# A change to a kernel

A Trainium2 kernel in raw Bass for eight cores. Each change is traced through the code before it is run; then its result is given, and at the end why.

## The inputs

From the reference program:

~~~python
D_MODEL = 1024
BATCH = 1
SEQ = 1024
DEPTH = 1
N_MEM = 256
MEM_HEADS = 4
MEM_HEAD_DIM = D_MODEL // MEM_HEADS
HEAD_DIM = 64
SWA_HEADS = D_MODEL // HEAD_DIM
SWA_KV_HEADS = 4
WINDOW = 128
BLOCK = 128
REL_BUCKETS = 32
REL_MAX_DIST = 128
CONV_WIDTH = D_MODEL
CONV_K = 3
D_FF = 2816
EPS = 1e-6
NEG_INF = -1e30
POS_PAD = 1 << 30
Q_WIDTH = SWA_HEADS * HEAD_DIM
KV_WIDTH = SWA_KV_HEADS * HEAD_DIM
IN_WIDTHS = (Q_WIDTH, KV_WIDTH, KV_WIDTH, CONV_WIDTH, CONV_WIDTH, CONV_WIDTH, D_MODEL, D_MODEL)
IN_WIDTH = Q_WIDTH + 2 * KV_WIDTH + 3 * CONV_WIDTH + 2 * D_MODEL
kernel_name = "hybrid_gated_swa_shortconv_macaron"
_drawn_inputs = setup_inputs
def setup_inputs(seed: int = 0) -> dict:
    key = jax.random.key(seed)
    ks = jax.random.split(key, 24)
    f32 = jnp.float32
    def dense(k, shape, fan_in):
        return jax.random.normal(k, shape, f32) * (fan_in ** -0.5)
    def gain(k, shape):
        return 1.0 + 0.05 * jax.random.normal(k, shape, f32)
    L = DEPTH
    x = jax.random.normal(ks[0], (BATCH, SEQ, D_MODEL), f32)
    mem = jax.random.normal(ks[1], (BATCH, N_MEM, D_MODEL), f32)
    offsets = jax.random.randint(ks[2], (BATCH, 1), 0, 1024, dtype=jnp.int32)
    positions = offsets + jnp.arange(SEQ, dtype=jnp.int32)[None, :]
    return {
        "x": x,
        "mem": mem,
        "positions": positions,
        "rel_bias": 0.5 * jax.random.normal(ks[3], (REL_BUCKETS, SWA_HEADS), f32),
        "ffn1_norm": gain(ks[4], (L, D_MODEL)),
        "ffn1_w_gu": dense(ks[5], (L, D_MODEL, 2 * D_FF), D_MODEL),
        "ffn1_w_down": dense(ks[6], (L, D_FF, D_MODEL), D_FF),
        "mix_norm": gain(ks[7], (L, D_MODEL)),
        "w_in": dense(ks[8], (L, D_MODEL, IN_WIDTH), D_MODEL),
        "sinks": 0.5 * jax.random.normal(ks[9], (L, SWA_HEADS), f32),
        "conv_w": dense(ks[10], (L, CONV_K, CONV_WIDTH), CONV_K),
        "w_out": dense(ks[11], (L, D_MODEL, D_MODEL), D_MODEL),
        "xattn_norm": gain(ks[12], (L, D_MODEL)),
        "mem_norm": gain(ks[13], (L, D_MODEL)),
        "xattn_wq": dense(ks[14], (L, D_MODEL, D_MODEL), D_MODEL),
        "xattn_wkv": dense(ks[15], (L, D_MODEL, 2 * D_MODEL), D_MODEL),
        "xattn_wo": dense(ks[16], (L, D_MODEL, D_MODEL), D_MODEL),
        "ffn2_norm": gain(ks[17], (L, D_MODEL)),
        "ffn2_w_gu": dense(ks[18], (L, D_MODEL, 2 * D_FF), D_MODEL),
        "ffn2_w_down": dense(ks[19], (L, D_FF, D_MODEL), D_FF),
        "final_norm": gain(ks[20], (D_MODEL,)),
    }
def setup_inputs(seed=0):
    import zlib
    import numpy as np
    out = dict(_drawn_inputs(seed))
    spreads = {}
    factors = {'sinks': 8.0, 'xattn_norm': 8.0, 'mem_norm': 8.0, 'ffn2_norm': 3.254}
    for name, (base, spread) in spreads.items():
        noise = np.random.default_rng([zlib.crc32(name.encode()), seed]).standard_normal(out[name].shape)
        drawn = base * np.exp(spread * noise) if base else spread * noise
        out[name] = __import__('jax').numpy.asarray(drawn.astype(out[name].dtype))
    for name, factor in factors.items():
        out[name] = (out[name] * factor).astype(out[name].dtype)
    return out
~~~

## The kernel

This version passes the check below. Parts that the changes do not touch are left out, as marked.

~~~python
from contextlib import ExitStack
import numpy as np
import concourse.bass as bass
from concourse import mybir
F32, F32R, BF16, I32 = mybir.dt.float32, mybir.dt.float32r, mybir.dt.bfloat16, mybir.dt.int32
ALU, ACT, AX = mybir.AluOpType, mybir.ActivationFunctionType, mybir.AxisListType
CORES = 8
P = 128
D, S, F, M = 1024, 1024, 2816, 256
HALF = 512
DT, MT = D // P, M // P
HEADS, KVH, HD = 16, 4, 64
GROUP = HEADS // KVH
PAIRS = HEADS // 2
MEM_HEADS, MHD = 4, 256
BUCKETS, MAX_DIST, WINDOW = 32, 128, 128
EPS, MASKED = 1e-6, 1e30
POS_PAD, POS_HIGH = 1 << 30, 1 << 16
KEYS = 2 * P
TAPS = 3
CONV_TOK = P + TAPS - 1
BLOCK = 1024
FC = 256
CHUNKS = F // FC
BIAS_ROUNDS = 8
# ... lines 26 to 32 stand in the diff
            yield ("gu", n, c), 4
            if c >= 2:
                yield ("down", n, c - 2), 2
        yield ("down", n, CHUNKS - 2), 2
        yield ("down", n, CHUNKS - 1), 2
    yield from ffn(0)
    for j in range(3):
        yield ("mk", j), 1
    yield ("kv",), 4
    for c in range(2):
        yield ("q", c), 4
    for i in range(DT):
        yield ("cu", i), 2
    for name in ("b0", "b1", "ga0", "gc0", "ga1", "gc1"):
        yield (name,), 4
    for j in range(3, 6):
        yield ("mk", j), 1
    for c in range(2):
        yield ("wo", c), 4
    for j in range(6, 8):
        yield ("mk", j), 1
    for c in range(2):
        yield ("xq", c), 4
    for c in range(2):
        yield ("mv", c), 4
    for c in range(2):
        yield ("xo", c), 4
    yield from ffn(1)
FIRST, END = {}, {}
BLOCKS = 0
for _step, _n in stream():
    FIRST[_step] = BLOCKS
# ... lines 65 to 71 stand in the diff
SCORE_SLOT = (1, 2, 4, 5, 7, 8, 10, 11)
TURN_SLOT = tuple(s + 2 for s in SCORE_SLOT)
VALUE_SLOT = tuple(s + 3 for s in SCORE_SLOT)
CONV_TURN_SLOT = 14
GATES = ("b0", "b1", "ga0", "gc0", "ga1", "gc1")
GATE_BANK = {name: 4 + n % 3 for n, name in enumerate(GATES)}
MK_BANK = (6, 7, 6, 7, 6, 7, 6, 7)
GAIN_MEM = 4
AHEAD_PAIRS = [FIRST[("down", 1, c)] // 2 for c in (1, 4, 7)]
AHEAD_AT = [FIRST[("mv", 0)] + n for n in (10, 14, 18)]
RING = [m for m in range(BLOCKS // 2) if m not in AHEAD_PAIRS]
def slot_end(i):
    return END[("cu", i)] if i < DT else FIRST[("b0",)] + 2 * (i - DT + 1)
MEM_AFTER = FIRST[("gu", 0, MEM_AT - 2)]
def hs(h):
# ... lines 87 to 93 stand in the diff
        def sem(name):
            return ctx.enter_context(nc.semaphore(name))
        def overlay(*groups):
            size = lambda g: sum(int(np.prod(s[1:])) * (2 if d == BF16 else 4) for _, s, d in g)
            found, biggest = [], max(groups, key=size)
            for g in groups:
                if g is not biggest:
                    with ExitStack() as inner:
                        found += [inner.enter_context(nc.sbuf_tensor(*t)) for t in g]
            found += [ctx.enter_context(nc.sbuf_tensor(*t)) for t in biggest]
            byname = {t.name: t for t in found}
            return [byname[n] for g in groups for n, _, _ in g]
        raw = sb("raw", [P, RAW, BLOCK])
        wsp = sb("wsp", [P, SPLIT, 2, BLOCK], F32R)
        xs = sb("xs", [P, 2, D])
        hT = sb("hT", [P, 2, DT, 2 * P], F32R)
        memhT, gfin, result = overlay([("memhT", [P, 2, DT, M], F32R)],
                                      [("gfin", [P, D], F32), ("result", [P, D], F32)])
        kmT, ipos, ihigh, ilow, fhigh, flow, dhigh, dlow, wrap, mask = overlay(
            [("kmT", [P, 2, DT, M], F32R)],
# ... lines 114 to 117 left out
        (sil, act, actT, early, memx, memtok, hot, inrange,
         qtok, att, qT, pt, kz, vv, cv, ktok, gc, rbc, cuw, cuv, ahead_pad, ahead) = overlay(
            [("sil", [P, 2, 2, FC], F32), ("act", [P, 2, 2, FC], F32), ("actT", [P, 2, 2, 2 * FC], F32R),
             ("early", [P, DT, 2 * P], F32), ("memx", [P, DT, M], F32), ("memtok", [P, MT, D], F32),
             ("hot", [P, KPR, P], F32R), ("inrange", [P, KPR * P], F32)],
            [("qtok", [P, D], F32), ("att", [P, 2, HALF], F32), ("qT", [P, 2, DT, P], F32R),
             ("pt", [P, 2, 2, 4 * P], F32R),
             ("kz", [P, 2, 2, 2, KEYS], F32R), ("vv", [P, 2, 2, KVH * HD], F32R), ("cv", [P, DT, P], F32),
             ("ktok", [P, 2, KVH * HD], F32), ("gc", [P, HALF], F32),
             ("rbc", [P, 2 * P], F32), ("cuw", [P, 2, 2, CONV_TOK], F32), ("cuv", [P, 2, CONV_TOK], F32)],
            [("ahead_pad", [P, 2 * D + 2 * DT * P + 16 * P], F32), ("ahead", [P, 2 * len(AHEAD_PAIRS), BLOCK], F32)])
        junk = sb("junk", [P, D], BF16)
        held = sb("held", [P, CONST_COLS])
        ident = sb("ident", [P, P])
        ones = sb("ones", [P, P])
# ... lines 133 to 136 left out
        rstd = sb("rstd", [P, 6, 2])
        qscale = sb("qscale", [P, 2])
        nmx = sb("nmx", [P, HEADS])
        rsum = sb("rsum", [P, HEADS])
        rden = sb("rden", [P, HEADS])
        cnmx = sb("cnmx", [P, MEM_HEADS])
        crsum = sb("crsum", [P, MEM_HEADS])
        crden = sb("crden", [P, MEM_HEADS])
        bank = [ctx.enter_context(nc.psum_tensor(f"bank{n}", [P, HALF], F32))[:, :] for n in range(8)]
        rel_dram = nc.dram_tensor("rel_dram", (KEYS, P), F32)
# ... lines 147 to 159 stand in the diff
        made_consts, eps_made, tab_ready = sem("made_consts"), sem("eps_made"), sem("tab_ready")
        tab_high = sem("tab_high")
        rooted, rstd_made = sem("rooted"), sem("rstd_made")
        squared = sem("squared")
        qscale_made = sem("qscale_made")
        diag_made, rbc_mm, rbc_made = sem("diag_made"), sem("rbc_mm"), sem("rbc_made")
        h_high, h_low = sem("h_high"), sem("h_low")
        x_added, x_turned = sem("x_added"), sem("x_turned")
        silu_done, act_made, act_turned = sem("silu_done"), sem("act_made"), sem("act_turned")
        actT_high, actT_low, half_summed = sem("actT_high"), sem("actT_low"), sem("half_summed")
# ... lines 170 to 196 left out
        rep = early[:, :, :].rearrange("p (a b) t -> p a (b t)", a=2)
# ... lines 198 to 205 left out
        def come(n):
            if n // 2 in AHEAD_PAIRS:
                return ahead[:, 2 * AHEAD_PAIRS.index(n // 2) + n % 2, :]
            return raw[:, (2 * RING.index(n // 2) + n % 2) % RAW, :]
# ... lines 210 to 212 left out
            return (0, 1) if f == 0 else (1,)
        def per_tile(f, c, i):
            return 2 * c + i + 1 if f == 0 else 2 * CHUNKS + c + 1
        def chunk(f, c):
            return CHUNKS * f + c + 1
        def gu_bank(f, c, i):
            if f == 0:
                return bank[i] if c == 1 else bank[4 + i]
            return bank[6 + c % 2]
        def acc_bank(f, i, half):
# ... lines 223 to 228 stand in the diff
        def channel(norm, kt):
            return DT * norm + kt + 1
        def values_of(s):
            return (bank[7][:, :].rearrange("p (j g part d) -> p part j g d", j=2, g=2, part=2),
                    att[:, s // 2, :].rearrange("p (g j d) -> p j g d", g=2, j=GROUP)[:, s % 2 * 2:s % 2 * 2 + 2])
        def cu_bank(n):
            return bank[(6, 4, 5)[n % 3]]
        def x_bank(p):
            return bank[(4, 5, 2, 3)[p]]
        def tok_cols(norm):
            return slice(0, 2 * P) if norm < 2 else slice(P, 2 * P)
        block = ctx.enter_context(nc.Block())
        @block.sync
        def _(sp):
            def fetch(k):
                if k >= RAW // 2:
                    sp.wait_ge(*lows(2 * RING[k - RAW // 2] + 1))
                slot = 2 * k % RAW
                sp.dma_start(raw[:, slot:slot + 2, :].rearrange("p a n -> p (a n)"), weights[RING[k], :, :]
                             ).then_inc(raw_in[k % (RAW // 2)], 16)
            def fetch_ahead(k):
                sp.wait_ge(block_done, END[("mk", 5)])
                sp.dma_start(ahead[:, 2 * k:2 * k + 2, :].rearrange("p a n -> p (a n)"), weights[AHEAD_PAIRS[k], :, :]
                             ).then_inc(ahead_in[k], 16)
            def distances(r):
                if r == 0:
                    sp.wait_ge(rel_out, 16)
                    sp.wait_ge(h_low, DT)
                if r >= 2:
                    sp.wait_ge(hot_made, r - 1)
                for g in range(4):
# ... lines 260 to 273 stand in the diff
            for k, m in list(enumerate(RING))[HALVED // 2:]:
                if m == FIRST[("gu", 0, 3)] // 2:
                    sp.wait_ge(rel_made, 1)
                    sp.dma_start(bass.AP(rel_dram, 0, [[P, P], [P * P, 2], [1, P]]),
                                 dhigh[:, 0:2 * P].rearrange("p (a q) -> p a q", a=2)).then_inc(rel_out, 16)
# ... lines 279 to 286 stand in the diff
                    sp.wait_ge(block_done, END[("mv", 1)])
                    sp.dma_start(gfin[:, :], bass.AP(final_gain.tensor, 0, [[0, P], [1, D]])).then_inc(gfin_in, 16)
            sp.wait_ge(scaled_out[0], 1)
            sp.dma_start(out[:, hs(0)], result[:, hs(0)]).then_inc(out_done, 16)
            sp.wait_ge(out_done, 32)
        @block.gpsimd
        def _(pool):
            pool.memset(ident[:, :], 0.0).then_inc(made_consts, 1)
            pool.memset(ones[:, :], 1.0).then_inc(made_consts, 1)
            pool.wait_ge(made_consts, 2)
            pool.affine_select(out=ident[:, :], in_=ident[:, :], compare_op=ALU.not_equal, fill=1.0,
                               base=0, pattern=[[-1, P]], channel_multiplier=1).then_inc(made_consts, 1)
            pool.wait_ge(high_made, 2)
            pool.dma_start(ipos[:, :], places).then_inc(pos_in, 16)
            pool.wait_ge(high_made, MEM_AFTER)
            pool.dma_start(memtok[:, :, :], mem).then_inc(mem_in, 16)
            pool.dma_start(memx[:, :, :], memT).then_inc(mem_in, 16)
            pool.wait_ge(const_in, 16)
# ... lines 305 to 310 left out
            for i in range(DT):
# ... lines 312 to 327 left out
            pool.wait_ge(gfin_in, 16)
            pool.wait_ge(x_added, ADDED[3] + 1)
            pool.tensor_tensor(result[:, hs(0)], xs[:, 1, hs(0)], gfin[:, hs(0)], ALU.mult).then_inc(gained[0], 1)
        @block.tensor
        def _(pe):
# ... lines 333 to 336 left out
            def parts(n, a, b):
                return [wsp[:, n % SPLIT, part, a:b] for part in range(2)]
            def both(src, kt, cols):
                return [src[:, part, kt, cols] for part in range(2)]
            def rows(step, blocks, outs, tokens, source, norm=None):
                for b in blocks:
                    n = FIRST[step] + b
                    if n >= HALVED:
                        pe.wait_ge(*lows(n))
                    for k in range(2):
                        kt = 2 * b + k
                        if n < HALVED:
                            pe.wait_ge(*((half_low, n + 1), lows(n))[k])
                        if norm is not None:
                            pe.wait_ge(h_low, channel(norm, kt))
                        for o, cols in zip(outs, tokens):
                            ins = three(o, both(source, kt, cols), parts(n, k * HALF, (k + 1) * HALF),
                                        kt == 0, kt == DT - 1)
                    ins.then_inc(block_done, 1)
            def columns(n, o, source, cols):
                pe.wait_ge(*lows(n))
                for kt in range(DT):
                    ins = three(o, parts(n, kt * P, (kt + 1) * P), both(source, kt, cols), kt == 0, kt == DT - 1)
                ins.then_inc(block_done, 1)
            def conv_columns(n, o):
                pe.wait_ge(*lows(FIRST[("cu", 0)] + n))
                conv_tokens = slice(2 * P - CONV_TOK, 2 * P)
                for kt in range(DT):
                    w_high, w_low = parts(FIRST[("cu", 0)] + n, kt * P, (kt + 1) * P)
# ... lines 366 to 371 stand in the diff
                    pe.wait_ge(act_made, per_tile(f, c - 1 - (c == 2), 1))
# ... lines 373 to 378 stand in the diff
                        after_first_block()
            def turn_act(f, c):
                tiles = tiles_of(f)
                W = len(tiles) * P
                pe.wait_ge(act_made, per_tile(f, c, len(tiles) - 1))
                if c >= 1:
                    pe.wait_ge(actT_low, chunk(f, c) - 1)
                if f == 0 and c == MEM_AT:
                    pe.wait_ge(rbc_made, 1)
                for k in range(2):
                    for i in range(len(tiles)):
                        ins = pe.transpose(turn_bank(f)[:, k * W + i * P:k * W + (i + 1) * P],
                                           act[:, c % 2, i, k * P:(k + 1) * P], ident[:, :])
                ins.then_inc(act_turned, 1)
            def down(f, c):
                tiles = tiles_of(f)
                W = len(tiles) * P
                pe.wait_ge(actT_low, chunk(f, c))
                def product(k, half):
                    n = FIRST[("down", f, c)] + k
                    pe.wait_ge(*lows(n))
                    for i in range(len(tiles)):
                        ins = three(acc_bank(f, i, half),
                                    [actT[:, c % 2, part, k * W + i * P:k * W + (i + 1) * P] for part in range(2)],
                                    parts(n, half * HALF, (half + 1) * HALF), c == 0 and k == 0,
                                    c == CHUNKS - 1 and k == 1)
                    return ins
# ... lines 406 to 414 left out
            def bias_round(r, s):
# ... lines 416 to 420 left out
                for k in range(KPR // 2):
                    ins = pe.matmul(bank[7][:, k * 8 * HEADS:(k + 1) * 8 * HEADS], hot[:, s * KPR // 2 + k, :],
                                    tabs[:, :, :].rearrange("p a n -> p (a n)"), start=True, stop=True)
                ins.then_inc(bias_mm, 1)
            def spread(use, o):
                pe.wait_ge(diag_made, 2 * use + 2)
                for t in range(2):
                    ins = pe.matmul(o[:, tok(t)], ones[:, :], diag[:, t, :], start=True, stop=True)
                ins.then_inc(rbc_mm, 1)
            def turn_x(stage, p, o):
                tiles = (0, 1) if stage == 1 else (1,)
                W = len(tiles) * P
                for k in range(2):
                    for i, t in enumerate(tiles):
                        kt = 2 * p + k
                        ins = pe.transpose(o[:, k * W + i * P:k * W + (i + 1) * P], xs[:, t, kt * P:(kt + 1) * P],
                                           ident[:, :])
                ins.then_inc(x_turned, 1)
            def memory_keys(j):
                if j >= 2:
                    pe.wait_ge(mk_low, j - 1)
                columns(FIRST[("mk", j)], bank[MK_BANK[j]][:, 0:M], memhT, slice(0, M))
# ... lines 443 to 450 stand in the diff
                    if with_bias:
                        bias_round(c - 3, 0)
                    if c >= 2:
                        down(f, c - 2)
                    if with_bias:
                        bias_round(c - 3, 1)
                    if f == 0 and c == MEM_AT:
                        pe.wait_ge(actT_low, chunk(0, c - 1))
                        spread(0, turn_bank(0))
                turn_act(f, CHUNKS - 1)
                down(f, CHUNKS - 2)
# ... lines 462 to 468 stand in the diff
            for p in range(4):
                pe.wait_ge(x_added, ADDED[1] - 2 + 2 * (p // 2))
                if p >= 2:
                    pe.wait_ge(h_low, channel(1, 2 * (p - 2) + 1))
                turn_x(1, p, bank[4 + p % 2])
                if p == 1:
                    pe.wait_ge(bias_made, 2 * BIAS_ROUNDS)
                    memory_keys(1)
            memory_keys(2)
            rows(("kv",), range(4), [bank[0], bank[1]], [tok(0), tok(1)], hT, norm=1)
# ... lines 479 to 482 left out
            for pr in range(2):
                for t in range(2):
                    ins = pe.transpose(bank[4][:, pr * KEYS + t * P:pr * KEYS + (t + 1) * P],
                                       ktok[:, t, pr * P:(pr + 1) * P], ident[:, :])
            ins.then_inc(k_turned, 1)
            rows(("q", 1), range(4), [bank[3]], [tok(1)], hT)
            def turn_q(c, o):
                pe.wait_ge(q_made, c + 1)
                for k in range(4):
                    ins = pe.transpose(o[:, k * P:(k + 1) * P], qtok[:, (4 * c + k) * P:(4 * c + k + 1) * P], ident[:, :])
                ins.then_inc(q_turned, 1)
            turn_q(0, bank[5])
            def scores(j):
# ... lines 496 to 503 left out
                three(bank[j % 2][:, :], both(qT, j, slice(0, P)),
                      [kz[:, part, j // 4, :, :].rearrange("p g k -> p (g k)") for part in range(2)],
                      True, True).then_inc(qk_done, 1)
            def turn_weights(j):
# ... lines 508 to 510 left out
                for g in range(2):
                    for t in range(2):
                        ins = pe.transpose(bank[2 + j % 2][:, (2 * g + t) * P:(2 * g + t + 1) * P],
                                           bias[:, pair_head(j, g), tok(t)], ident[:, :])
                ins.then_inc(p_turned, 1)
            def values(j):
# ... lines 517 to 519 left out
                elif j % 2 == 0:
                    pe.wait_ge(values_summed, j // 2)
                for g in range(2):
                    kvh = pair_head(j, g) // GROUP
                    at = (2 * (j % 2) + g) * 2 * HD
                    for t in range(2):
                        p_high, p_low = (pt[:, j % 2, part, (2 * g + t) * P:(2 * g + t + 1) * P] for part in range(2))
                        v_cols = slice(kvh * HD, (kvh + 1) * HD)
                        pe.matmul(bank[7][:, at:at + 2 * HD], p_high, vv[:, :, t, v_cols], start=t == 0, stop=False)
                        ins = pe.matmul(bank[7][:, at:at + HD], p_low, vv[:, 0, t, v_cols], start=False, stop=t == 1)
                ins.then_inc(pv_done, 1)
            for i in range(SLOTS):
                if i < DT:
                    for n in (2 * i, 2 * i + 1):
                        if n == 0:
                            pe.wait_ge(mk_low, 3)
                        elif n == 1:
                            pe.wait_ge(kz_low, 2)
                        elif n == 2:
# ... lines 539 to 542 left out
                else:
                    name, blocks = GATES[(i - DT) // 2], range(2 * (i % 2), 2 * (i % 2) + 2)
                    gate = (i - DT) // 2
                    if i % 2 == 0 and gate < 3:
                        pe.wait_ge(cu_summed, 2 * DT - 2 + gate)
                    elif i % 2 == 0:
# ... lines 549 to 553 left out
                if i in SCORE_SLOT:
                    scores(SCORE_SLOT.index(i))
                if i in TURN_SLOT:
                    turn_weights(TURN_SLOT.index(i))
                if i in VALUE_SLOT:
                    values(VALUE_SLOT.index(i))
                if i == CONV_TURN_SLOT:
                    pe.wait_ge(scored, PAIRS)
                    for e in range(2):
                        pe.wait_ge(conv_made, 4 * e + 4)
                        for k in range(4):
                            ins = pe.transpose(bank[e][:, k * P:(k + 1) * P], cv[:, 4 * e + k, :], ident[:, :])
                        ins.then_inc(conv_turned, 1)
            def turn_merged(e):
                pe.wait_ge(merged, e + 1)
                for k in range(4):
                    ins = pe.transpose(bank[2 + e][:, k * P:(k + 1) * P], att[:, e, k * P:(k + 1) * P], ident[:, :])
                ins.then_inc(m_turned, 1)
# ... lines 572 to 579 left out
            for c in range(2):
                n0 = FIRST[("wo", c)]
                pe.wait_ge(bconv, 2)
                for b in range(4):
                    if c == 0 and b % 2 == 0:
                        pe.wait_ge(mT_low, b // 2 + 1)
                    rows(("wo", c), (b,), [bank[c]], [slice(0, P)], qT)
# ... lines 587 to 594 left out
            def turn_xq(c):
                pe.wait_ge(xq_made, c + 1)
                for k in range(4):
                    ins = pe.transpose(bank[2 + c][:, k * P:(k + 1) * P], qtok[:, (4 * c + k) * P:(4 * c + k + 1) * P],
                                       ident[:, :])
                ins.then_inc(xq_turned, 1)
            def cross_scores(pr):
# ... lines 602 to 604 left out
                for h in (2 * pr, 2 * pr + 1):
                    for k in range(2):
                        ins = three(bank[pr][:, h % 2 * M:(h % 2 + 1) * M], both(qT, 2 * h + k, slice(0, P)),
                                    both(kmT, 2 * h + k, slice(0, M)), k == 0, k == 1)
                ins.then_inc(xqk_done, 1)
            def turn_cross(pr):
                for h in (2 * pr, 2 * pr + 1):
                    pe.wait_ge(xnormed, h + 1)
                    for m in range(MT):
                        at = (h % 2 * MT + m) * P
                        ins = pe.transpose(bank[2 + pr][:, at:at + P], sx[:, h, m * P:(m + 1) * P], ident[:, :])
                ins.then_inc(xp_turned, 1)
            def cross_values(pr):
                pe.wait_ge(xpt_low, pr + 1)
                pe.wait_ge(mv_low, 2 * pr + 2)
                for h in (2 * pr, 2 * pr + 1):
                    for d in range(2):
                        at = (h % 2 * 2 + d) * P
                        for m in range(MT):
                            ins = three(bank[6 + pr][:, at:at + P],
                                        [vm[:, part, m, (2 * h + d) * P:(2 * h + d + 1) * P] for part in range(2)],
                                        [px[:, pr, part, (h % 2 * MT + m) * P:(h % 2 * MT + m + 1) * P]
                                         for part in range(2)], m == 0, m == 1)
                ins.then_inc(xpv_done, 1)
            turn_xq(0)
            v_rows = lambda c, blocks: rows(("mv", c), blocks, [bank[6 - 2 * c], bank[7 - 2 * c]],
                                            [slice(0, P), slice(P, 2 * P)], memhT)
# ... lines 632 to 637 left out
            pe.wait_ge(h_low, channel(2, DT - 1))
# ... lines 639 to 650 left out
            for c in range(2):
                for b in range(4):
# ... lines 653 to 657 left out
                    rows(("xo", c), (b,), [bank[c]], [slice(0, P)], hT)
            ffn(1, lambda: turn_half(1))
        @block.scalar
        def _(e):
            emitted = 0
            def keep(upto):
                nonlocal emitted
                for n in range(emitted, min(upto, BLOCKS)):
                    if n // 2 in AHEAD_PAIRS:
                        e.wait_ge(ahead_in[AHEAD_PAIRS.index(n // 2)], 16)
                    else:
                        turn, slot = divmod(RING.index(n // 2), RAW // 2)
                        e.wait_ge(raw_in[slot], 16 * (turn + (2 * slot >= HALVED)))
# ... lines 671 to 677 left out
            def high(norm, kt, source):
                e.activation(hT[:, 0, kt, tok_cols(norm)], source, ACT.Copy, scale=gn[:, norm, kt:kt + 1]
                             ).then_inc(h_high, 1)
# ... lines 681 to 688 left out
                             bias=epst[:, 0:1], scale=1.0 / D).then_inc(rooted, 1)
            def high_turned(stage, p, o):
                W = 2 * P if stage == 1 else P
                e.wait_ge(x_turned, 4 * (stage - 1) + p + 1)
                for k in range(2):
                    high(stage, 2 * p + k, o[:, k * W:(k + 1) * W])
            def mk_evac(j):
                after(END[("mk", j)])
                e.activation(kmT[:, 0, j, :], bank[MK_BANK[j]][:, 0:M], ACT.Copy).then_inc(mk_high, 1)
            e.dma_start(held[:, :], consts).then_inc(const_in, 16)
# ... lines 699 to 717 stand in the diff
                def actT_high_of(c):
                    e.wait_ge(act_turned, chunk(f, c))
                    e.activation(actT[:, c % 2, 0, 0:len(tiles) * 2 * P], turn_bank(f)[:, 0:len(tiles) * 2 * P], ACT.Copy
                                 ).then_inc(actT_high, 1)
                for c in range(CHUNKS):
                    after(END[("gu", f, c)])
                    if c == 0:
                        e.wait_ge(rstd_made, 1 if f == 0 else 5)
                    for i, t in enumerate(tiles):
                        e.activation(sil[:, c % 2, i, :], gu_bank(f, c, i)[:, 0:FC], ACT.Silu,
# ... lines 728 to 730 left out
                    if f == 0 and c == MEM_AT:
                        e.wait_ge(mem_in, 32)
                        square_root((0, 1), 4, memtok, 2)
                    if f == 0 and c == MEM_AT + 2:
                        e.wait_ge(mem_scaled, DT)
# ... lines 736 to 748 left out
            square_root((0, 1), 1, xs, 4)
# ... lines 750 to 769 left out
            for g in range(2):
                own = slice(g * HD, (g + 1) * HD)
# ... lines 772 to 775 left out
            def exponents(j):
                e.wait_ge(maxed, j + 1)
                for g in range(2):
                    h = pair_head(j, g)
                    ins = e.activation(bias[:, h, :], bias[:, h, :], ACT.Exp, bias=nmx[:, h:h + 1],
                                       accum_out=rsum[:, h:h + 1])
                ins.then_inc(exp_done, 1)
# ... lines 783 to 803 left out
            for i in range(SLOTS):
                if i < DT:
                    after(slot_end(i) - 1)
                    conv_high(2 * i)
                if i - 1 in VALUE_SLOT[1::2]:
                    value_high(VALUE_SLOT[1::2].index(i - 1))
                keep(slot_end(i) + SPLIT - 2)
                if i - 1 in SCORE_SLOT:
                    exponents(SCORE_SLOT.index(i - 1))
                after(slot_end(i))
                if i < DT:
# ... lines 815 to 817 left out
                if i in TURN_SLOT:
                    pt_high_of(TURN_SLOT.index(i))
                if 1 <= i <= DT:
# ... lines 821 to 823 left out
                if i >= DT and i % 2 == 1:
                    gate_evac(GATES[(i - DT) // 2])
# ... lines 826 to 841 left out
            square_root((1,), 2, xs, 6)
# ... lines 843 to 884 left out
            square_root((1,), 3, xs, 7)
            ffn(1)
            for half in range(2):
                e.wait_ge(x_added, ADDED[3] + half + 1)
                e.wait_ge(squared, 8 + half)
                e.activation(junk[:, hs(half)], xs[:, 1, hs(half)], ACT.Square, accum_out=ss[:, half:half + 1]
# ... lines 891 to 900 left out
        def _(e):
# ... lines 902 to 912 left out
            def low(norm, kt, source):
                e.wait_ge(h_high, channel(norm, kt))
                cols = tok_cols(norm)
                e.scalar_tensor_tensor(out=hT[:, 1, kt, cols], in0=source, scalar=gn[:, norm, kt:kt + 1],
                                       in1=hT[:, 0, kt, cols].bitcast(F32), op0=ALU.mult, op1=ALU.subtract
                                       ).then_inc(h_low, 1)
            def reciprocal(row, tiles, n):
                e.wait_ge(rooted, n)
                part = rstd[:, row, tiles[0]:tiles[-1] + 1]
                e.reciprocal(part, part).then_inc(rstd_made, 1)
                e.wait_ge(rstd_made, n)
            def diagonal(row):
                for t in range(2):
                    e.tensor_scalar(diag[:, t, :], ident[:, :], rstd[:, row, t:t + 1], 1.0, ALU.mult, ALU.mult
                                    ).then_inc(diag_made, 1)
            def low_turned(stage, p, o):
                W = 2 * P if stage == 1 else P
                e.wait_ge(h_high, channel(stage, 2 * p + 1))
                for k in range(2):
                    low(stage, 2 * p + k, o[:, k * W:(k + 1) * W])
            def minus(dst, source, high):
                return e.tensor_tensor(dst, source, high.bitcast(F32), ALU.subtract)
            def add_residual(stage, half, scale):
                tiles = (0, 1) if stage == 0 else (1,)
                for i, t in enumerate(tiles):
                    e.scalar_tensor_tensor(out=xs[:, t, hs(half)], in0=residual_bank(stage, i, half)[:, :], scalar=scale,
                                           in1=xs[:, t, hs(half)], op0=ALU.mult, op1=ALU.add).then_inc(x_added, 1)
            def mk_evac(j):
                keep(END[("mk", j)] + SPLIT - 2)
# ... lines 942 to 953 stand in the diff
                steps = 0
                def step(*made):
                    nonlocal steps
                    for ins in made:
                        ins.then_inc(pos_step, 1)
                    steps += len(made)
                    e.wait_ge(pos_step, steps)
                e.wait_ge(pos_in, 16)
                step(e.tensor_scalar(ihigh[:, :], ipos[:, :], 16, None, ALU.arith_shift_right),
                     e.tensor_scalar(ilow[:, :], ipos[:, :], POS_HIGH - 1, None, ALU.bitwise_and))
# ... lines 964 to 982 left out
            def one_hot(r):
                e.wait_ge(rep_in[r % 2], 64 * (r // 2 + 1))
                if r == 0:
                    e.wait_ge(const_in, 16)
# ... lines 987 to 993 left out
            def bias_evac(r, s):
                n, keys = KPR // 2, slice(r * KPR + s * KPR // 2, r * KPR + (s + 1) * KPR // 2)
# ... lines 996 to 999 left out
                parts = bank[7][:, :].rearrange("p (k part g h) -> p part k g h", k=n, part=2, g=4)
# ... lines 1001 to 1006 left out
            def memory_apply():
# ... lines 1008 to 1010 left out
                for kt in range(DT):
                    if kt in (3, 6):
                        keep(END[("down", 0, MEM_AT - 2)] + SPLIT - 2 + kt // 3)
                    e.scalar_tensor_tensor(out=memx[:, kt, :], in0=memx[:, kt, :], scalar=gn[:, GAIN_MEM, kt:kt + 1],
                                           in1=dlow[:, 0:M], op0=ALU.mult, op1=ALU.mult).then_inc(mem_scaled, 1)
            def ffn(f):
                tiles = tiles_of(f)
                def actT_low_of(c):
                    e.wait_ge(actT_high, chunk(f, c))
                    W = len(tiles) * 2 * P
# ... lines 1021 to 1039 left out
                    if f == 0 and c == MEM_AT + 2:
                        e.wait_ge(memh_high, 1)
                        minus(memhT[:, 1, :, :].rearrange("p a m -> p (a m)"),
                              memx[:, :, :].rearrange("p a m -> p (a m)"),
                              memhT[:, 0, :, :].rearrange("p a m -> p (a m)")).then_inc(memh_low, 1)
                    if f == 0 and 2 <= c < 2 + BIAS_ROUNDS:
                        one_hot(c - 2)
                keep(END[("down", f, CHUNKS - 3)] + SPLIT - 2)
                if f == 0:
                    bias_evac(BIAS_ROUNDS - 1, 1)
# ... lines 1050 to 1056 stand in the diff
            e.wait_ge(half_summed, 1)
            add_residual(0, 0, 0.5)
            e.wait_ge(block_done, END[("down", 0, CHUNKS - 1)])
            add_residual(0, 1, 0.5)
            mk_evac(0)
            low_turned(1, 0, bank[4])
            low_turned(1, 1, bank[5])
            mk_evac(1)
            low_turned(1, 2, bank[4])
            low_turned(1, 3, bank[5])
            reciprocal(1, (0, 1), 3)
# ... lines 1068 to 1079 left out
            for g in range(2):
                own = slice(g * HD, (g + 1) * HD)
# ... lines 1082 to 1090 left out
            def score(j):
                h0, h1 = pair_head(j, 0), pair_head(j, 1)
                heads = slice(h0, h1 + 1, h1 - h0)
# ... lines 1094 to 1136 left out
            for i in range(SLOTS):
                if i < DT:
# ... lines 1139 to 1141 left out
                if i < DT:
# ... lines 1143 to 1145 left out
                if i in SCORE_SLOT:
                    score(SCORE_SLOT.index(i))
                if i in TURN_SLOT:
                    j = TURN_SLOT.index(i)
                    e.wait_ge(pt_high, j + 1)
                    minus(pt[:, j % 2, 1, :], bank[2 + j % 2][:, :], pt[:, j % 2, 0, :]).then_inc(pt_low, 1)
                if 1 <= i <= DT:
                    conv_taps(i - 1)
                if i - 1 in VALUE_SLOT[1::2]:
                    value_sum(VALUE_SLOT[1::2].index(i - 1))
# ... lines 1156 to 1228 left out
            e.wait_ge(gfin_in, 16)
            e.wait_ge(x_added, ADDED[3] + 2)
            e.tensor_tensor(result[:, hs(1)], xs[:, 1, hs(1)], gfin[:, hs(1)], ALU.mult).then_inc(gained[1], 1)
# ... lines 1232 to 1238 left out
def weight_blocks(w):
    def moving(m):
        return m.reshape(DT // 2, 2, P, HALF).transpose(0, 2, 1, 3).reshape(-1, P, BLOCK)
    def still(m):
        return m.reshape(DT, P, P).transpose(1, 0, 2).reshape(1, P, BLOCK)
# ... lines 1244 to 1248 left out
    for step, _ in stream():
        name = step[0]
        if name == "gu":
            gu, n = w[f"ffn{step[1] + 1}_w_gu"][0], step[2] * FC
            yield moving(np.concatenate([gu[:, n:n + FC], gu[:, F + n:F + n + FC]], 1))
        elif name == "down":
            yield w[f"ffn{step[1] + 1}_w_down"][0][step[2] * FC:(step[2] + 1) * FC].reshape(2, P, BLOCK)
        elif name == "mk":
            yield still(w["xattn_wkv"][0][:, step[1] * P:(step[1] + 1) * P])
        elif name == "mv":
            yield moving(w["xattn_wkv"][0][:, D:][:, hs(step[1])])
        elif name == "kv":
            yield moving(np.concatenate([k, v], 1))
        elif name == "q":
            yield moving(q[:, hs(step[1])])
        elif name == "cu":
            cols = slice(step[1] * P, (step[1] + 1) * P)
            yield np.concatenate([still(c[:, cols]), still(u[:, cols])], 0)
        elif name in GATES:
            yield moving(gates[name[:-1]][:, hs(int(name[-1]))])
        else:
            yield moving(w[{"wo": "w_out", "xq": "xattn_wq", "xo": "xattn_wo"}[name]][0][:, hs(step[1])])
def launch_arrays(x, mem, positions, rel_bias, ffn1_norm, mix_norm, sinks, conv_w, xattn_norm, mem_norm, ffn2_norm,
                  final_norm, **w):
    def channels(a):
        return a.reshape(a.shape[0], DT, P).transpose(2, 1, 0)
    def tokens(a):
        return a.reshape(-1, P, D).transpose(1, 0, 2)
    blocks = np.concatenate(list(weight_blocks(w)), 0)
    gains = np.stack([g.reshape(DT, P).T for g in (ffn1_norm[0], mix_norm[0], xattn_norm[0], ffn2_norm[0], mem_norm[0])], 1)
# ... lines 1279 to 1282 left out
    same = {
        "mem": tokens(mem[0]), "memT": channels(mem[0]),
        "weights": blocks.reshape(BLOCKS // 2, 2, P, BLOCK).transpose(0, 2, 1, 3).reshape(-1, P, 2 * BLOCK),
        "final_gain": final_norm,
        "consts": np.concatenate([gains.reshape(P, -1), table.reshape(P, -1), np.tile(limits, (4, 1)),
                                  channels(conv_w[0]).reshape(P, -1), np.tile(sinks.reshape(1, -1), (P, 1))], 1),
    }
    xp = np.concatenate([np.zeros((P, D), x.dtype), x[0]], 0)
    pp = np.concatenate([np.full(P, POS_PAD, positions.dtype), positions[0]], 0)
    for c in range(CORES):
        near = xp[c * P:(c + 2) * P]
# ... lines 1294 to 1301 stand in the diff
            for arrays in launch_arrays(**{k: np.asarray(v) for k, v in inputs.items()})]
    nc = bass.Bass("TRN2", target_bir_lowering=False)
    args = [nc.dram_tensor(f"in_{n}", maps[0][f"in_{n}"].shape, mybir.dt.from_np(maps[0][f"in_{n}"].dtype),
                           kind="ExternalInput").ap() for n in INPUTS]
    out = nc.dram_tensor("out", (P, D), F32, kind="ExternalOutput").ap()
    build(nc, *args, out)
    results = run_bass_kernel_spmd(nc, maps, core_ids=list(range(CORES))).results
    return np.concatenate([np.asarray(r["out"]) for r in results], 0)[None]
~~~

## The check

Each version is built for the chip and then run in the instruction-level simulator with its race detector on. The run must end, and the outputs must be finite and agree with the reference within bounds. A version can fail by a data race, a semaphore race, a deadlock, NaN or inf, wrong values, a read of memory that it has not written, or a refusal by the build. The simulator fills memory that was never written with NaN and refuses most reads of bytes that still belong to an earlier tile.

## Change 1, to the kernel above

~~~diff
--- before.py
+++ after.py
@@ -26,7 +26,7 @@
 MEM_AT = 6
 KPR = KEYS // 4 // BIAS_ROUNDS
 RAW, SPLIT = 8, 6
-WARM_UP = 15
+WARM_UP, WARM_UP_MORE = 8, 6
 def stream():
     def ffn(n):
         for c in range(CHUNKS):
@@ -65,7 +65,8 @@
     BLOCKS += _n
     END[_step] = BLOCKS
 HALVED = 4
-XT_PARTS = (0, 1, 2, 4, 6, DT)
+X_PARTS = (0, 1, 2, 4, 6, DT)
+X_BANK = (6, 7, 2, 2, 3, 3, 6, 6)
 CONSTS = (5 * DT, 4 * HEADS, 2, DT * TAPS, HEADS)
 AT_GAINS, AT_TABLE, AT_LIMITS, AT_CONV, AT_SINKS, CONST_COLS = (sum(CONSTS[:n]) for n in range(len(CONSTS) + 1))
 SLOTS = DT + 12
@@ -87,7 +88,7 @@
     return slice(h * HALF, (h + 1) * HALF)
 def tok(t):
     return slice(t * P, (t + 1) * P)
-def build(nc, x, xT, mem, memT, weights, consts, places, final_gain, out):
+def build(nc, x, mem, memT, weights, consts, places, final_gain, out):
     with ExitStack() as ctx:
         def sb(name, shape, dt=F32):
             return ctx.enter_context(nc.sbuf_tensor(name, shape, dt))
@@ -147,13 +148,14 @@
         raw_in = [sem(f"raw_in{n}") for n in range(RAW // 2)]
         half_in = [sem(f"half_in{k}") for k in range(2)]
         first_in = {n: sem(f"first_in{n}") for n in range(1, HALVED)}
-        xT_in = [sem(f"xT_in{n}") for n in range(len(XT_PARTS) - 1)]
+        x_in = [sem(f"x_in{n}") for n in range(len(X_PARTS) - 1)]
+        first_turned = sem("first_turned")
         half_high, half_low = sem("half_high"), sem("half_low")
         ahead_in = [sem(f"ahead_in{n}") for n in range(len(AHEAD_PAIRS))]
         high_made = sem("high_made")
         low_made = sem("low_made")
         block_done = sem("block_done")
-        x_in, mem_in, const_in, pos_in, gfin_in = (sem(n) for n in ("x_in", "mem_in", "const_in", "pos_in", "gfin_in"))
+        mem_in, const_in, pos_in, gfin_in = (sem(n) for n in ("mem_in", "const_in", "pos_in", "gfin_in"))
         rel_out = sem("rel_out")
         rep_in = [sem("rep_in0"), sem("rep_in1")]
         out_done = sem("out_done")
@@ -223,6 +225,8 @@
             return bank[2 * i + half]
         def turn_bank(f):
             return bank[6] if f == 0 else bank[2]
+        def first_turn(kt):
+            return bank[X_BANK[kt]][:, kt % 2 * 2 * P:(kt % 2 + 1) * 2 * P]
         def residual_bank(stage, i, half):
             return (acc_bank(0, i, half), bank[half], bank[half], acc_bank(1, i, half))[stage]
         ADDED = (0, 4, 6, 8)
@@ -260,14 +264,14 @@
                     sp.dma_start(rep[32 * g:32 * g + 32, r % 2, :],
                                  bass.AP(rel_dram, (g * KEYS // 4 + r * KPR) * P, [[0, 32], [1, KPR * P]])
                                  ).then_inc(rep_in[r % 2], 16)
-            def fetch_xT(n):
-                part = slice(XT_PARTS[n], XT_PARTS[n + 1])
-                sp.dma_start(early[:, part, :], xT[:, part, :]).then_inc(xT_in[n], 16)
+            def fetch_x(n):
+                part = slice(X_PARTS[n] * P, X_PARTS[n + 1] * P)
+                sp.dma_start(xs[:, :, part], x[:, :, part]).then_inc(x_in[n], 16)
             for k in range(2):
-                fetch_xT(k)
+                fetch_x(k)
                 sp.dma_start(raw[:, 0, hs(k)], weights[0, :, hs(k)]).then_inc(half_in[k], 16)
             for n in range(1, HALVED):
-                fetch_xT(n + 1)
+                fetch_x(n + 1)
                 sp.dma_start(raw[:, n, :], weights[n // 2, :, n % 2 * BLOCK:(n % 2 + 1) * BLOCK]
                              ).then_inc(first_in[n], 16)
             at = {FIRST[("gu", 0, r + 3)] // 2 + (r == 0): r for r in range(BIAS_ROUNDS)}
@@ -279,8 +283,6 @@
                 if m in at:
                     distances(at[m])
                 fetch(k)
-                if 2 * m == RAW - 2:
-                    sp.dma_start(xs[:, :, :], x).then_inc(x_in, 16)
                 if 2 * m in AHEAD_AT:
                     fetch_ahead(AHEAD_AT.index(2 * m))
                 if 2 * m == FIRST[("gu", 1, 4)]:
@@ -366,6 +368,15 @@
                     pe.matmul(o[:, 0:2 * CONV_TOK], w_high, hT[:, :, kt, conv_tokens], start=kt == 0, stop=False)
                     ins = pe.matmul(o[:, 0:CONV_TOK], w_low, hT[:, 0, kt, conv_tokens], start=False, stop=kt == DT - 1)
                 ins.then_inc(block_done, 1)
+            def turn_first(b):
+                for k in range(2):
+                    kt = 2 * b + k
+                    if kt in X_PARTS:
+                        pe.wait_ge(x_in[X_PARTS.index(kt)], 16)
+                    for t in range(2):
+                        ins = pe.transpose(bank[X_BANK[kt]][:, k * 2 * P + t * P:k * 2 * P + (t + 1) * P],
+                                           xs[:, t, kt * P:(kt + 1) * P], ident[:, :])
+                    ins.then_inc(first_turned, 1)
             def gate_up(f, c, after_first_block):
                 tiles = tiles_of(f)
                 if f == 0 and c >= 2:
@@ -373,6 +384,8 @@
                 if f == 1 and c >= 2:
                     pe.wait_ge(act_made, per_tile(f, c - 2, 0))
                 for b in range(4):
+                    if f == 0 and c == 0 and b < 3:
+                        turn_first(b + 1)
                     rows(("gu", f, c), (b,), [gu_bank(f, c, i) for i in range(len(tiles))],
                          [tok(t) for t in tiles], hT, norm=3 * f if c == 0 else None)
                     if b == 0:
@@ -443,8 +456,6 @@
             def ffn(f, after_first_block=lambda: None):
                 for c in range(CHUNKS):
                     gate_up(f, c, after_first_block if c == 0 else lambda: None)
-                    if c == 0 and f == 0:
-                        pe.wait_ge(made_consts, 3)
                     if c >= 1:
                         turn_act(f, c - 1)
                     with_bias = f == 0 and 3 <= c < 3 + BIAS_ROUNDS
@@ -462,7 +473,11 @@
                 down(f, CHUNKS - 1)
             pe.wait_ge(made_consts, 2)
             for _ in range(WARM_UP):
-                pe.matmul(bank[7][:, 0:P], ones[:, :], ones[:, :], start=True, stop=True)
+                pe.matmul(bank[3][:, 0:P], ones[:, :], ones[:, :], start=True, stop=True)
+            pe.wait_ge(made_consts, 3)
+            turn_first(0)
+            for _ in range(WARM_UP_MORE):
+                pe.matmul(bank[3][:, 0:P], ones[:, :], ones[:, :], start=True, stop=True)
             ffn(0)
             pe.wait_ge(memh_low, 1)
             memory_keys(0)
@@ -699,19 +714,24 @@
             e.wait_ge(made_consts, 2)
             e.activation(junk[:, 0:1], ones[:, 0:1], ACT.Copy)
             e.wait_ge(const_in, 16)
-            for kt in range(2 * HALVED):
-                n, k = divmod(kt, 2)
-                if kt in XT_PARTS:
-                    e.wait_ge(xT_in[XT_PARTS.index(kt)], 16)
-                high(0, kt, early[:, kt, :])
-                if n == 0:
-                    e.wait_ge(half_in[k], 16)
-                elif k == 0:
-                    e.wait_ge(first_in[n], 16)
+            def half_high_of(n, k):
                 e.activation(wsp[:, n, 0, hs(k)], raw[:, n, hs(k)], ACT.Copy).then_inc((half_high, high_made)[k], 1)
+            for k in range(2):
+                e.wait_ge(first_turned, k + 1)
+                high(0, k, first_turn(k))
+                e.wait_ge(half_in[k], 16)
+                half_high_of(0, k)
+            for n in range(1, HALVED):
+                e.wait_ge(first_turned, 2 * n + 2)
+                for k in range(2):
+                    high(0, 2 * n + k, first_turn(2 * n + k))
+                e.wait_ge(first_in[n], 16)
+                for k in range(2):
+                    half_high_of(n, k)
             emitted = HALVED
             keep(RAW)
-            e.wait_ge(x_in, 16)
+            for part_in in x_in:
+                e.wait_ge(part_in, 16)
             square_root((0, 1), 0, xs, 0)
             def ffn(f):
                 tiles = tiles_of(f)
@@ -942,12 +962,19 @@
                 e.wait_ge(mk_high, j + 1)
                 minus(kmT[:, 1, j, :], bank[MK_BANK[j]][:, 0:M], kmT[:, 0, j, :]).then_inc(mk_low, 1)
             e.memset(epst[:, :], EPS).then_inc(eps_made, 1)
-            for kt in range(2 * HALVED):
-                n, k = divmod(kt, 2)
-                low(0, kt, early[:, kt, :])
+            def half_low_of(n, k):
                 e.wait_ge((half_high, high_made)[k], n + 1)
                 e.tensor_tensor(wsp[:, n, 1, hs(k)], raw[:, n, hs(k)], wsp[:, n, 0, hs(k)].bitcast(F32), ALU.subtract
                                 ).then_inc((half_low, low_made)[k], 1)
+            for k in range(2):
+                low(0, k, first_turn(k))
+                half_low_of(0, k)
+            for n in range(1, HALVED):
+                e.wait_ge(h_high, channel(0, 2 * n + 1))
+                for k in range(2):
+                    low(0, 2 * n + k, first_turn(2 * n + k))
+                for k in range(2):
+                    half_low_of(n, k)
             emitted = HALVED
             keep(SPLIT)
             def look_at_positions():
@@ -1050,7 +1077,8 @@
                 actT_low_of(CHUNKS - 1)
             look_at_positions()
             e.wait_ge(made_consts, 3)
-            e.wait_ge(x_in, 16)
+            for part_in in x_in:
+                e.wait_ge(part_in, 16)
             ffn(0)
             e.tensor_copy(bias[:, :, KEYS:].rearrange("p h a -> p (h a)"), snk).then_inc(sink_set, 1)
             keep(END[("down", 0, CHUNKS - 1)] + SPLIT - 2)
@@ -1294,8 +1322,8 @@
         pos_q, pos_k = pp[(c + 1) * P:(c + 2) * P], pp[c * P:(c + 2) * P]
         places = np.concatenate([np.tile(pos_q, (P, 1)), np.tile(pos_k, (P, 1)), pos_q.reshape(P, 1),
                                  pos_k.reshape(2, P).T], 1)
-        yield {"x": tokens(near), "xT": channels(near), **same, "places": places}
-INPUTS = ("x", "xT", "mem", "memT", "weights", "consts", "places", "final_gain")
+        yield {"x": tokens(near), **same, "places": places}
+INPUTS = ("x", "mem", "memT", "weights", "consts", "places", "final_gain")
 def kernel(**inputs):
     from concourse.bass_utils import run_bass_kernel_spmd
     maps = [{f"in_{n}": np.ascontiguousarray(a) for n, a in arrays.items()}
~~~

### Trace

1. The diff, hunk by hunk.
 - Constants: `WARM_UP` 15 becomes 8, plus `WARM_UP_MORE` 6. `XT_PARTS` becomes `X_PARTS`, and `X_BANK = (6,7,2,2,3,3,6,6)` is new.
 - `build` loses the argument `xT`.
 - Semaphores: five `xT_in` and one `x_in` become five `x_in` and `first_turned`.
 - `first_turn(kt)` is a view of 256 columns in a PSUM bank.
 - SP: `fetch_x` fills column parts of `xs`. The later whole load of `xs` goes.
 - PE: `turn_first(b)` is added, called ahead of the warm-up remainder and in `gate_up`. The ident wait moves. Warm-up writes bank 3 instead of bank 7.
 - ACT and DVE: the first eight channels read PSUM instead of `early`, with a new order for blocks 1 to 3. Both later wait on every `x_in`.
 - Host: `xT` leaves the arrays and `INPUTS`.

2. Load of `xs`. Are all parts fetched? `fetch_x(k)` gives n = 0, 1, and `fetch_x(n + 1)` gives 2, 3, 4. With `slice(X_PARTS[n] * P, X_PARTS[n + 1] * P)` the columns are 0:128, 128:256, 256:512, 512:768, 768:1024. That covers `xs` [128, 2, 1024] exactly. The host array is `tokens(near)`, shape (128, 2, 1024), so `x[:, :, part]` matches. Each semaphore receives one DMA of 16 and is waited for at 16, so no two DMAs can fill one count.

3. PE waits on these parts: `if kt in X_PARTS: pe.wait_ge(x_in[X_PARTS.index(kt)], 16)`. kt = 0, 1, 2, 4, 6 map to indices 0 to 4. kt 3, 5 and 7 lie in the part of the preceding kt. kt = 8 never occurs, so the index 5 is never formed.

4. Constants on PE. `ones` is read after `made_consts` 2. Pool's third increment follows its own wait for 2, so 2 means both memsets. `ident` is read after `pe.wait_ge(made_consts, 3)`, now ahead of `turn_first(0)`. The removed wait in `ffn` is covered by that earlier one on the same engine.

5. Shape and layout. `turn_first` writes `k * 2 * P + t * P` in bank `X_BANK[kt]`, and kt % 2 equals k, so `first_turn(kt)` names the same columns. kt 0: bank 6, 0:256. kt 1: bank 7, 256:512. kt 5: bank 3, 256:512. kt 7: bank 6, 256:512. The result is channels on partitions and tokens t*128+p in columns, which is what `channels(near)` held. Operand and output are all fp32, each in one bank. Both t writes precede every read, so all 256 columns are written. The increment sits on the t = 1 transpose, and the Trainium skill's TensorE page states that matmuls, transposes being such, start and complete in program order.

6. Could PE and a reader meet in one bank? The skill's PSUM page makes any two engines on one bank and quadrant an error, reads with reads included, so each pair is traced.
 - First trip: PE writes bank 6 (`first_turned` 1), then bank 7 (2). ACT reads 6 after 1 while PE may write 7, a different bank. Warm-up then writes bank 3, which nobody reads yet.
 - `turn_first(1)` writes bank 2 before rows b = 0. `turn_first(2)` writes bank 3 before b = 1, on the same engine as the warm-up writes and after them.
 - Last trip: `turn_first(3)` writes bank 6 again, before rows b = 2. Has kt 0 been read there by then? Rows b = 0 executed `pe.wait_ge(h_low, channel(norm, kt))` with 1 and 2. `h_low` 1 is DVE's completed read of bank 6, itself behind ACT's through `h_high`. The reuse is ordered.

7. ACT against DVE on one bank. kt 0: DVE's `low` waits `h_high` 1, ACT having finished with bank 6. ACT then moves to bank 7, the reason kt 0 and kt 1 are in different banks. DVE takes bank 7 after `h_high` 2. For n = 1, ACT reads bank 2 twice. DVE would collide on kt 2 while ACT reads kt 3 if it waited for only 3, but it has `e.wait_ge(h_high, channel(0, 2 * n + 1))`, value 4. For n = 2 it is 6 with bank 3, and for n = 3 it is 8 with bank 6. ACT one block ahead is on another bank each time: 3 against 2, 6 against 3. While PE writes both halves of a shared bank, ACT holds at `first_turned` 2n+2 = 4, 6, 8, so it never reads a half-made bank.

8. Later users of these banks. `gate_up` c = 0 accumulates in banks 4 and 5 and c = 1 uses 0 and 1, so a transpose between the blocks clears no bits of an open group. `turn_act(0, 0)` writes bank 6 after rows b = 3 waited `h_low` 7 and 8. Bank 7 is next used at c = 3, banks 2 and 3 by `down(0, 0)` at c = 2, all behind `h_low` 8. Those first writes do not depend on what the transposes left.

9. Can it stop? ACT for n = 1 needs `first_turned` 4, issued before rows 0. For n = 2 it needs 6, from `turn_first(2)`, which stands behind rows 0; those need `h_low` 2, `half_low` 1 and the low part of block 0. ACT and DVE supply these in their k loop, before n = 1. For n = 3 it needs 8, behind rows 1; those need `h_low` 4, `half_low` 2 and block 1's low part, all from n = 1 trips. No cycle. SP issues the first parts without waiting.

10. Weight halves. ACT on block n increments `half_high` then `high_made` to n+1; DVE's `half_low_of` waits for exactly those values. `half_in[0]`, `half_in[1]` and `first_in[n]` still precede the raw reads. Counts end at 4 for each, and `emitted = HALVED` continues from them. The body of `lows` is left out, but `low_made` still rises in block order.

11. `xs` later. ACT squares and DVE adds the residual after all five `x_in`. DVE's first write to `xs` follows `half_summed` and, before that, `h_high` 8, which stands behind `first_turned` 8, so PE's reads of `xs` are over.

12. `early` now serves only as `rep`, filled by DMA. `distances(0)` keeps the wait for `h_low` DT, now stricter than needed. DVE's operand legality: `low` has one PSUM tensor input and one SBUF input, and `gn` is ready through ACT's `const_in` wait and `h_high`. Semaphore totals stay equal. `INPUTS` order matches `build(nc, x, mem, memT, ...)`. The left-out lines might name the old `x_in`, but nothing printed suggests it.

13. Weighing: no fault was found. The riskiest new access is `turn_first(3)` overwriting bank 6, closed by the `h_low` waits in `rows`; next is ACT and DVE sharing banks 2, 3 and 6, closed by the wait for `channel(0, 2 * n + 1)`. The forecast is that the version runs and agrees with the reference.

Verdict before the run: it passes the check (chance of passing: 93 in 100).

### Result

The version passed the check. It also gave the right result on a Trainium2 chip.

## Why change 1 passed

A near version failed with a data race:

~~~text
PsumBankConflict: PSUM bank conflict (core 0): DVE READ(bank2) and the earlier Activation READ(bank2) both use PSUM bank 2, partitions 0-31, and nothing orders them: the earlier instruction is Activation instruction #9 and engine DVE is only synchronized with Activation instructions through #7.
Prior Instruction I-3504 : ACT Activation out=[dt.float32r@hT_set+768:[[4096, 128], [1, 256]]] in=[dt.float32@bank2_set+256:[[512, 128], [1, 256]], 0, dt.float32@held_set+3:[[146, 128], [1, 1]], 0] func=ActivationFunctionType.Copy  update:S[h_high]++1
[cut]
~~~

From that version to this one:

~~~diff
--- before.py
+++ after.py
@@ -715,13 +715,18 @@
             e.activation(junk[:, 0:1], ones[:, 0:1], ACT.Copy)
             e.wait_ge(const_in, 16)
-            for kt in range(2 * HALVED):
-                n, k = divmod(kt, 2)
-                e.wait_ge(first_turned, kt + 1 if kt < 2 else 2 * n + 2)
-                high(0, kt, first_turn(kt))
-                if n == 0:
-                    e.wait_ge(half_in[k], 16)
-                elif k == 0:
-                    e.wait_ge(first_in[n], 16)
+            def half_high_of(n, k):
                 e.activation(wsp[:, n, 0, hs(k)], raw[:, n, hs(k)], ACT.Copy).then_inc((half_high, high_made)[k], 1)
+            for k in range(2):
+                e.wait_ge(first_turned, k + 1)
+                high(0, k, first_turn(k))
+                e.wait_ge(half_in[k], 16)
+                half_high_of(0, k)
+            for n in range(1, HALVED):
+                e.wait_ge(first_turned, 2 * n + 2)
+                for k in range(2):
+                    high(0, 2 * n + k, first_turn(2 * n + k))
+                e.wait_ge(first_in[n], 16)
+                for k in range(2):
+                    half_high_of(n, k)
             emitted = HALVED
             keep(RAW)
@@ -958,10 +963,17 @@
                 minus(kmT[:, 1, j, :], bank[MK_BANK[j]][:, 0:M], kmT[:, 0, j, :]).then_inc(mk_low, 1)
             e.memset(epst[:, :], EPS).then_inc(eps_made, 1)
-            for kt in range(2 * HALVED):
-                n, k = divmod(kt, 2)
-                low(0, kt, first_turn(kt))
+            def half_low_of(n, k):
                 e.wait_ge((half_high, high_made)[k], n + 1)
                 e.tensor_tensor(wsp[:, n, 1, hs(k)], raw[:, n, hs(k)], wsp[:, n, 0, hs(k)].bitcast(F32), ALU.subtract
                                 ).then_inc((half_low, low_made)[k], 1)
+            for k in range(2):
+                low(0, k, first_turn(k))
+                half_low_of(0, k)
+            for n in range(1, HALVED):
+                e.wait_ge(h_high, channel(0, 2 * n + 1))
+                for k in range(2):
+                    low(0, 2 * n + k, first_turn(2 * n + k))
+                for k in range(2):
+                    half_low_of(n, k)
             emitted = HALVED
             keep(SPLIT)
~~~

The easiest place to break was two readers of one PSUM bank. `X_BANK = (6, 7, 2, 2, 3, 3, 6, 6)` puts both channels of block 1 in bank 2, of block 2 in bank 3 and of block 3 in bank 6. The PSUM skill page forbids two engines on one bank and quadrant at once, read against read included.

The near version's DVE called `low(0, kt, first_turn(kt))` per channel, so at kt 2 it waited only for `h_high` 3. ACT, after a weight half, went on to kt 3 in the same bank. The message prints that ACT read: `bank2_set+256`, `hT_set+768` (3 × 256) and `held_set+3`, which is kt 3. The DVE instruction itself is not printed, but the counts place it: ACT alternated `high` and a weight half there, so two instructions before #9 (kt 3) is #7, the `high` for kt 2. DVE was therefore synchronized only through `h_high` 3, which is the state in which it reads kt 2 from bank 2.

The passing version adds `e.wait_ge(h_high, channel(0, 2 * n + 1))` on DVE, values 4, 6 and 8, so ACT has finished both channels. ACT's grouping of the two `high` calls only brings that wait's end earlier. ACT one block ahead uses another bank. Channels 0 and 1 need no pair wait, being in banks 6 and 7. Bank 6 is rewritten by `turn_first(3)` only after rows 0 waited for `h_low` 1 and 2.

The trace in hindsight. The forecast was right. Step 7 decided it: it said DVE "would collide on kt 2 while ACT reads kt 3 if it waited for only 3", which the near version's message bears out, and quoted the wait that closes it. Step 13 ranked the bank 6 reuse above this hazard; the near run shows the shared-bank reads were a real break. Step 10 left the body of `lows` unseen and step 12 left open whether unprinted lines name the old `x_in`; the simulator pass settles that no such fault appears there. The chip run was reported right separately.

To carry over. When two engines start reading transposed data straight from PSUM, check each pair of tiles that shares a bank and quadrant: unless other waits keep the two engines' reads there apart, the second reader must wait until the first has finished every tile there, not only the tile it needs.
